# A change to a kernel

A Trainium2 kernel in raw Bass. Each change is traced through the code before it is run; then its result is given, and at the end why.

## The inputs

From the reference program:

~~~python
D_MODEL = 1024
BATCH = 1
SEQ = 1024
DEPTH = 2
GRID_W = 64
CTX_LEN = 256
HEAD_DIM = 64
GROUP_HEADS = 4
GROUP_WIDTH = GROUP_HEADS * HEAD_DIM
N_MIXERS = 4
MIX_WIDTH = N_MIXERS * GROUP_WIDTH
KV_HEADS = 2
KV_GROUPS = GROUP_HEADS // KV_HEADS
KV_WIDTH = KV_HEADS * HEAD_DIM
GDN_CONV = 3
GDN_CHUNK = 64
HGRN_CHUNK = 16
Q_BLOCK = 128
WINDOW = 128
ROPE_THETA = 10000.0
D_FF = 2816
FFN_CONV = 3
N_MOD = 6
EPS = 1e-6
NEG = -1e30
F32 = jnp.float32
IN_SIZES = (
    3 * GROUP_WIDTH,
    GROUP_WIDTH,
    2 * GROUP_HEADS,
    2 * GROUP_HEADS,
    GROUP_WIDTH,
    2 * KV_WIDTH,
    GROUP_WIDTH,
    2 * KV_WIDTH,
    GROUP_WIDTH,
    2 * GROUP_WIDTH,
    GROUP_WIDTH,
    GROUP_WIDTH,
)
IN_WIDTH = sum(IN_SIZES)
kernel_name = 'hybrid_parallel_heads_dit_block'
_drawn_inputs = setup_inputs
def setup_inputs(seed: int = 0) -> dict:
    key = jax.random.key(seed)
    ks = jax.random.split(key, 25)
    def normal(k, shape, scale):
        return jax.random.normal(k, shape, F32) * scale
    def gain(k, shape):
        return 1.0 + 0.05 * jax.random.normal(k, shape, F32)
    dt = jnp.exp(jax.random.uniform(ks[14], (DEPTH, 2, GROUP_HEADS), F32, math.log(1e-3), math.log(1e-1)))
    return {
        'x': normal(ks[0], (BATCH, SEQ, D_MODEL), 1.0),
        'c': normal(ks[1], (BATCH, D_MODEL), 1.0),
        'ctx': normal(ks[2], (BATCH, CTX_LEN, D_MODEL), 1.0),
        'c_ctx': normal(ks[3], (D_MODEL,), 1.0),
        'ada_w': normal(ks[4], (DEPTH, D_MODEL, N_MOD * D_MODEL), D_MODEL ** -0.5),
        'ada_b': normal(ks[5], (DEPTH, N_MOD * D_MODEL), 0.02),
        'norm_pre_mix': gain(ks[6], (DEPTH, D_MODEL)),
        'norm_post_mix': gain(ks[7], (DEPTH, D_MODEL)),
        'norm_pre_ffn': gain(ks[8], (DEPTH, D_MODEL)),
        'norm_post_ffn': gain(ks[9], (DEPTH, D_MODEL)),
        'w_in': normal(ks[10], (DEPTH, D_MODEL, IN_WIDTH), D_MODEL ** -0.5),
        'w_out': normal(ks[11], (DEPTH, MIX_WIDTH, D_MODEL), MIX_WIDTH ** -0.5),
        'gdn_conv_w': normal(ks[12], (DEPTH, GDN_CONV, 3 * GROUP_WIDTH), GDN_CONV ** -0.5),
        'gdn_a_log': jnp.log(jax.random.uniform(ks[13], (DEPTH, 2, GROUP_HEADS), F32, 1.0, 16.0)),
        'gdn_dt_bias': dt + jnp.log(-jnp.expm1(-dt)),
        'gdn_norm': gain(ks[15], (DEPTH, HEAD_DIM)),
        'attn_q_norm': gain(ks[16], (DEPTH, HEAD_DIM)),
        'attn_k_norm': gain(ks[17], (DEPTH, HEAD_DIM)),
        'swa_sink': normal(ks[18], (DEPTH, GROUP_HEADS), 0.5),
        'hgrn_lb_raw': normal(ks[19], (DEPTH, 2, GROUP_WIDTH), 0.5),
        'hgrn_norm': gain(ks[20], (DEPTH, HEAD_DIM)),
        'ffn_w_up': normal(ks[21], (DEPTH, D_MODEL, 2 * D_FF), D_MODEL ** -0.5),
        'ffn_conv_w': normal(ks[22], (DEPTH, FFN_CONV, 2 * D_FF), FFN_CONV ** -0.5),
        'ffn_conv_b': normal(ks[23], (DEPTH, 2 * D_FF), 0.02),
        'ffn_w_down': normal(ks[24], (DEPTH, D_FF, D_MODEL), D_FF ** -0.5),
    }
def setup_inputs(seed=0):
    import zlib
    import numpy as np
    out = dict(_drawn_inputs(seed))
    spreads = {}
    factors = {'gdn_norm': 2.953,
     'attn_q_norm': 8.0,
     'attn_k_norm': 8.0,
     'swa_sink': 59.076,
     'hgrn_lb_raw': 7.213,
     'hgrn_norm': 2.904,
     'ffn_conv_b': 4.096}
    for name, (base, spread) in spreads.items():
        noise = np.random.default_rng([zlib.crc32(name.encode()), seed]).standard_normal(out[name].shape)
        drawn = base * np.exp(spread * noise) if base else spread * noise
        out[name] = jnp.asarray(drawn.astype(out[name].dtype))
    for name, factor in factors.items():
        out[name] = (out[name] * factor).astype(out[name].dtype)
    return out
~~~

## The kernel

This version passes the check below. Parts that the changes do not touch are left out, as marked.

~~~python
from contextlib import ExitStack
import numpy as np
import concourse.bass as bass
from concourse import mybir
ALU = mybir.AluOpType
ACT = mybir.ActivationFunctionType
F32 = mybir.dt.float32
F32R = mybir.dt.float32r
U32 = mybir.dt.uint32
BF16 = mybir.dt.bfloat16
AX_X = mybir.AxisListType.X
P = 128
D_MODEL = 1024
SEQ = 1024
CTX = 256
T = SEQ + CTX
DEPTH = 2
HD = 64
# ... lines 19 to 22 left out
KF = D_FF // P
# ... lines 24 to 28 left out
T_HF, T_HI, T_BK, T_BV, T_CK, T_CV, T_GK, T_GV, T_GQ, T_Z, T_BQ, T_CQ, T_HQ, T_HG, T_BETA = (
# ... lines 30 to 32 left out
N_IN = 27
# ... lines 34 to 38 left out
V_GCONV = V_POST_FFN + KD
V_FCONV = V_GCONV + 18
V_FBIAS = V_FCONV + 3 * 2 * KF
V_GNORM = V_FBIAS + 2 * KF
V_QNORM = V_GNORM + 1
V_KNORM = V_QNORM + 1
V_HNORM = V_KNORM + 1
# ... lines 46 to 48 left out
V_SINK = V_LB + DEPTH * 4
# ... lines 50 to 53 left out
N_BLOCKS = ITEM_START[1] + N_IN * ITEM[1]
# ... lines 55 to 104 left out
class Chip:
    def __init__(self, nc):
        self.nc = nc
        self.count = 0
# ... lines 109 to 114 left out
    def sb(self, stack, name, shape, dt=F32, side=None):
        return stack.enter_context(self.nc.sbuf_tensor(f"{name}_{self.count}", shape, dt, side=side))
# ... lines 117 to 120 left out
    def banks(self, stack, name, n):
        return stack.enter_context(self.nc.psum_tensor(f"{name}_{self.count}", [P, n * 512], F32))
    def sem(self, stack, name):
        return stack.enter_context(self.nc.semaphore(f"{name}_{self.count}"))
    def sems(self, stack, name, n):
        return [self.sem(stack, f"{name}{i}") for i in range(n)]
    def mark(self, name):
        if name not in self.lent:
            if len(self.lent) == len(self.marks):
                self.marks.append(Mark(self.sem(self.whole, f"mark{len(self.marks)}")))
            self.lent[name] = self.marks[len(self.lent)]
        return self.lent[name]
# ... lines 133 to 136 left out
    def vec(self, col, n=1):
        return self.vecs[:, col:col + n]
# ... lines 139 to 144 left out
        self.sem, self.base = sem, 0
    def at(self, n):
        return self.base + n
def load_phase(k, a):
    with k.phase() as st:
        own_a, vecs_dve, diff_act, own_v = (k.sem(st, s) for s in ("own_a", "vecs_dve", "diff_act", "own_v"))
        vecs_in, x_in = k.sem(st, "vecs_in"), k.sem(st, "x_in")
        with k.nc.Block() as block:
# ... lines 153 to 163 left out
            def _(act):
# ... lines 165 to 167 left out
                for l in range(DEPTH):
                    act.activation(k.all_sink[:, l], k.all_vecs[:, l, V_SINK:V_SINK + H], ACT.Copy,
                                   scale=-float(HD ** 0.5))
# ... lines 171 to 220 left out
def row_factor(k, act, own, out, sums, width):
    act.activation(out, sums, ACT.Ln, scale=1.0 / width, bias=k.eps[:, 0:1]).then_inc(own, 1)
    act.wait_ge(own, 1)
    act.sem_inc(own, -1)
    act.activation(out, out, ACT.Exp, scale=-0.5).then_inc(own, 1)
    act.wait_ge(own, 1)
    act.sem_inc(own, -1)
class Norm:
    def __init__(self, k, st, n, m_shift, m_scale, sq, acc, r, ps, spill=None, ada=None):
        self.k, self.n, self.m_shift, self.m_scale = k, n, m_shift, m_scale
        self.sq, self.acc, self.r, self.ps, self.spill, self.ada = sq, acc, r, ps, spill, ada
        self.sq_full, self.sq_free = k.sems(st, "sq_full", 2), k.sems(st, "sq_free", 2)
        self.acc_pe, self.sum_act, self.root_dve = (k.sem(st, s) for s in ("acc_pe", "sum_act", "root_dve"))
        self.scaled, self.hi_dve, self.hi_pool = (k.sem(st, s) for s in ("scaled", "round_dve", "round_pool"))
        self.even_pe, self.odd_pe, self.spilled = k.sem(st, "even_pe"), k.sem(st, "odd_pe"), k.sem(st, "spilled")
        self.own_a, self.own_v, self.own_p = (k.sem(st, s) for s in ("norm_act", "norm_dve", "norm_pool"))
        self.ada_in = [k.mark(f"ada_in{i}") for i in range(KD)]
        self.cond_done, self.ada_done, self.rows_done, self.turned = (
            k.mark(s) for s in ("ada_cond", "ada_done", "ada_rows", "ada_turned"))
    def load_ada(self, eng, first):
        for i in range(first, KD, 2):
            eng.dma_start(self.ada_place(i), self.ada[:, i]).then_inc(self.ada_in[i].sem, 16)
    def close(self):
        if self.ada is not None:
            for m in self.ada_in + self.k.x_tiles:
                m.base += 16
            for m in (self.cond_done, self.ada_done, self.rows_done, self.turned):
                m.base += 1
    def sync(self, sp):
        if self.ada is not None:
            self.load_ada(sp, 0)
        if self.spill is not None:
            sp.dma_start(self.spill, self.k.xT[:, :, :]).then_inc(self.spilled, 16)
    def scalar(self, act, between):
        k, n, r = self.k, self.n, self.r
# ... lines 256 to 261 stand in the diff
            if t >= 2:
                act.wait_ge(self.sq_free[t % 2], 1)
                act.sem_inc(self.sq_free[t % 2], -1)
            act.activation(self.sq[:, t % 2, 0:n], k.xT[:, t, 0:n], ACT.Square).then_inc(self.sq_full[t % 2], 1)
        between()
        act.wait_ge(self.sum_act, 1)
        act.sem_inc(self.sum_act, -1)
        row_factor(k, act, self.own_a, r[:, 0:n], self.ps[:, 0:n], D_MODEL)
        act.sem_inc(self.root_dve, 1)
        if self.ada is not None:
            act.wait_ge(self.ada_done.sem, self.ada_done.at(1))
            for i, place in enumerate(self.ada_sums):
                ins = act.activation(self.ada_rows[:, i, :], place, ACT.Copy)
            ins.then_inc(self.rows_done.sem, 1)
# ... lines 276 to 293 left out
    def vector(self, dve, between):
# ... lines 295 to 324 left out
        dve.wait_ge(self.root_dve, 1)
# ... lines 326 to 376 left out
def split_products(pe, ps, w, rhs, n_k, n, ready=None):
# ... lines 378 to 387 left out
def input_projection_phase(k, a, layer):
    with k.phase() as st:
        w_hi = k.sb(st, "w_hi", [P, 2, KD, P], F32R)
        raw, w_lo = k.twin(st, "w_raw", [P, 2, KD, P])
        out = k.sb(st, "rows", [P, 2, T])
        sq, acc = k.sb(st, "sq", [P, 2, T]), k.sb(st, "acc", [P, T])
        ps = [k.banks(st, f"ps{s}", 3) for s in range(2)]
        w_in, w_free, hi_dve, w_pe = (k.sems(st, s, 2) for s in ("w_in", "w_free", "hi_dve", "w_pe"))
        ps_full, ps_free = k.sems(st, "ps_full", 2), k.sems(st, "ps_free", 2)
        out_free = k.sems(st, "out_free", 2)
        own_a, own_v, mix_in = k.sem(st, "own_a"), k.sem(st, "own_v"), k.sem(st, "mix_in")
        pairs = N_IN // 2
        first_tile = N_IN - 1
        n_own = SEQ if layer == DEPTH - 1 else T
        whole_pairs = T_GQ // 2
# ... lines 403 to 405 left out
        ada_in, ada_free = k.sems(st, "item_in", 2), k.sems(st, "item_free", 2)
# ... lines 407 to 416 left out
        def load(sp, s, tile):
            sp.wait_ge(w_free[s], 1)
            sp.sem_inc(w_free[s], -1)
            sp.dma_start(raw[:, s], a["w_in"][layer, tile]).then_inc(w_in[s], 16)
# ... lines 421 to 424 left out
        def round_weights(act, s):
            act.wait_ge(w_in[s], 16)
            act.sem_inc(w_in[s], -16)
            act.activation(w_hi[:, s], raw[:, s], ACT.Copy).then_inc(own_a, 1)
# ... lines 429 to 431 left out
        def rest_of_weights(dve, s):
            dve.wait_ge(hi_dve[s], 1)
            dve.sem_inc(hi_dve[s], -1)
            dve.tensor_tensor(w_lo[:, s], raw[:, s], w_hi[:, s].bitcast(F32), ALU.subtract).then_inc(own_v, 1)
# ... lines 436 to 443 left out
        def multiply(pe, s, n, ready=None):
            pe.wait_ge(w_pe[s], 1)
            pe.sem_inc(w_pe[s], -1)
# ... lines 447 to 453 stand in the diff
            if next_item is not None:
# ... lines 455 to 461 stand in the diff
            act.dma_start(k.rows[tile][:, 0:n], out[:, s, 0:n]).then_inc(out_free[s], 16)
            if more:
                round_weights(act, s)
        with k.nc.Block() as block:
            @block.sync
            def _(sp):
                norm.sync(sp)
                load(sp, 0, N_IN - 1)
# ... lines 470 to 473 left out
                with sp.Fori(0, pairs - 1) as i:
# ... lines 475 to 515 left out
            def _(act):
# ... lines 517 to 523 left out
                act.activation(k.cact[:, :, :], k.cact[:, :, :], ACT.Silu).then_inc(own_a, 1)
# ... lines 525 to 527 left out
                load_item(act, 0, first_tile)
                collect(act, 0, first_tile, T, next_item=0)
# ... lines 530 to 540 stand in the diff
                    act.wait_ge(ps_free[s], 1)
                    act.sem_inc(ps_free[s], -1)
# ... lines 543 to 545 left out
def residual_phase(k, y, x, n, m_gate, reload=None):
    with k.phase() as st:
        sq = k.sb(st, "sq", [P, 2, T])
        acc = k.sb(st, "acc", [P, T])
        r = k.sb(st, "r", [P, T])
        ps = k.banks(st, "ps", 3)
        sq_full, sq_free = k.sems(st, "sq_full", 2), k.sems(st, "sq_free", 2)
        acc_pe, sum_act, root_dve = (k.sem(st, s) for s in ("acc_pe", "sum_act", "root_dve"))
        own_a, own_v, x_in, scaled = (k.sem(st, s) for s in ("own_a", "own_v", "x_in", "scaled"))
        own_p, x_dve = k.sem(st, "own_p"), k.sem(st, "x_dve")
# ... lines 556 to 561 stand in the diff
                        act.sem_inc(sq_free[t % 2], -1)
                    act.activation(sq[:, t % 2, 0:n], y[:, t, 0:n], ACT.Square).then_inc(sq_full[t % 2], 1)
                act.wait_ge(sum_act, 1)
                act.sem_inc(sum_act, -1)
                row_factor(k, act, own_a, r[:, 0:n], ps[:, 0:n], D_MODEL)
                act.sem_inc(root_dve, 1)
            @block.vector
            def _(dve):
                for t in range(KD):
                    dve.wait_ge(sq_full[t % 2], 1)
                    dve.sem_inc(sq_full[t % 2], -1)
                    if t == 0:
                        ins = dve.tensor_copy(acc[:, 0:n], sq[:, 0, 0:n])
                    else:
                        ins = dve.tensor_tensor(acc[:, 0:n], acc[:, 0:n], sq[:, t % 2, 0:n], ALU.add)
# ... lines 577 to 590 left out
                dve.wait_ge(root_dve, 1)
                dve.sem_inc(root_dve, -1)
# ... lines 593 to 642 left out
def rows_phase(k, jobs, trig=None):
    with k.phase() as st:
        raw = k.sb(st, "raw", [P, 2, T])
        sq = k.sb(st, "sq", [P, 2, T])
        r = k.sb(st, "r", [P, 2, T])
        rot = k.sb(st, "rot", [P, SEQ]) if trig is not None else None
        ps = [k.banks(st, f"ps{s}", 3) for s in range(2)]
        ps_rot = k.banks(st, "ps_rot", 2)
        raw_in, raw_free = k.sems(st, "raw_in", 2), k.sems(st, "raw_free", 2)
        centre_dve, taps_act, y_dve, sq_pe, sum_act, root_dve = (
# ... lines 653 to 656 left out
        own_a, own_v = k.sem(st, "own_a"), k.sem(st, "own_v")
# ... lines 658 to 663 left out
        def scalar_front(act, s, job):
            act.wait_ge(raw_in[s], 16)
            act.sem_inc(raw_in[s], -16)
            if job.taps is not None:
                act.activation(job.dest, raw[:, s, :], ACT.Copy,
                               scale=k.vec(V_GCONV + 6 + job.taps)).then_inc(own_a, 1)
# ... lines 670 to 689 left out
        def scalar_back(act, s, job):
            if job.width is not None:
# ... lines 692 to 695 left out
                act.activation(r[:, s, :], ps[s][:, 0:T], ACT.Sqrt, scale=1.0 / job.width,
                               bias=k.eps[:, 0:1]).then_inc(own_a, 1)
# ... lines 698 to 756 left out
        def tensor_front(pe, s, job):
            if job.width is not None:
                pe.wait_ge(sq_pe, 1)
                pe.sem_inc(sq_pe, -1)
                for lo, w in SEGS:
                    mm = pe.matmul(ps[s][:, lo:lo + w], k.const(C_BLK), sq[:, s, lo:lo + w], start=True, stop=True)
                mm.then_inc(sum_act, 1)
# ... lines 764 to 784 left out
        with k.nc.Block() as block:
            @block.sync
            def _(sp):
                for j, job in enumerate(jobs):
# ... lines 789 to 791 left out
                    sp.dma_start(raw[:, j % 2, :], k.rows[job.tile]).then_inc(raw_in[j % 2], 16)
# ... lines 793 to 805 left out
                    dve.sem_inc(r_free[s], -1)
# ... lines 807 to 874 stand in the diff
        soft = k.sb(st, "soft", [HD, T])
        came, a_dve, v_act, own_a, own_v = (k.sem(st, s) for s in ("came", "a_dve", "v_act", "own_a", "own_v"))
        g = slice(G_ROW, G_ROW + 2 * H)
        with k.nc.Block() as block:
            @block.sync
            def _(sp):
# ... lines 881 to 886 stand in the diff
                act.wait_ge(own_a, 1)
                act.sem_inc(own_a, -1)
                act.sem_inc(a_dve, 1)
# ... lines 890 to 895 stand in the diff
                act.wait_ge(own_a, 1)
                act.sem_inc(own_a, -1)
                act.activation(soft[g, :], soft[g, :], ACT.Ln, bias=1.0).then_inc(own_a, 1)
# ... lines 899 to 925 left out
def gdn_rows_phase(k, qkv):
    with k.phase() as st:
        raw = k.sb(st, "raw", [P, 3, T])
        sq = k.sb(st, "sq", [P, 2, T])
        ps = [k.banks(st, f"ps{s}", 3) for s in range(2)]
        factors = k.sb(st, "factors", [P, 4, T])
        r = [factors[:, j, :] for j in range(4)]
        raw_in = [k.mark(f"conv_in{s}") for s in range(3)]
        centre_done, tap_done, side_done, silu_done, sq_done, sums_done, ln_done, root_done, unit_done = (
# ... lines 935 to 937 left out
        with k.nc.Block() as block:
            @block.sync
            def _(sp):
                for j in range(6):
                    if j >= 3:
                        sp.wait_ge(side_done.sem, side_done.at(2 * (j - 2)))
                    sp.dma_start(raw[:, j % 3, :], k.rows[T_GDN[j]]).then_inc(raw_in[j % 3].sem, 16)
            @block.scalar
            def _(act):
                def centre(j):
                    act.wait_ge(raw_in[j % 3].sem, raw_in[j % 3].at(16 * (j // 3 + 1)))
                    act.activation(qkv[:, j, :], raw[:, j % 3, :], ACT.Copy, scale=k.vec(V_GCONV + 6 + j))\
                        .then_inc(centre_done.sem, 1)
                def silu(j):
                    act.wait_ge(side_done.sem, side_done.at(2 * j + 2))
                    act.activation(qkv[:, j, :], qkv[:, j, :], ACT.Silu).then_inc(silu_done.sem, 1)
# ... lines 954 to 1008 left out
def gdn_mixer_phase(k, qkv, bg_rows, out, with_ctx):
    with k.phase() as st:
# ... lines 1011 to 1031 left out
        after = k.sb(st, "after", [P, 2, NT, H])
# ... lines 1033 to 1066 left out
        w_done, w_copied, masks_done = mk("w_done"), mk("w_copied"), mk("masks_done")
# ... lines 1068 to 1108 left out
        with k.nc.Block() as block:
# ... lines 1110 to 1414 left out
            def _(act):
# ... lines 1416 to 1478 left out
                def key_solve(i):
# ... lines 1480 to 1484 left out
                    act.activation(wtn[:, :, :, :].rearrange("q d a t -> q (d a t)"), DT[:, :], ACT.Copy,
                                   scale=-1.0).then_inc(w_copied.sem, 1)
# ... lines 1487 to 1512 left out
            def _(dve):
                def prologue():
# ... lines 1515 to 1523 left out
                    for n in range(1, batches, 2):
# ... lines 1525 to 1527 left out
                        shape = "q c h f -> q (c h f)" if n < 5 else "q c r a f -> q (c r a f)"
# ... lines 1529 to 1746 left out
        for ms, n in ((g_done, 1), (kk_done, 1), (nm_done, 1), (attn_done, 1), (nbd_done, 1), (m0_done, 1), (t0_done, 1),
# ... lines 1748 to 1750 left out
            for m in ms:
                m.base += n * steps
        for m in o_begun + o_done:
            m.base += outs_before(steps)
        for m in state_done:
            m.base += 2 * steps + 1
def gdn_group(k, with_ctx):
    with k.phase() as st:
        qkv = k.sb(st, "qkv", [P, 6, T])
        bg_rows = k.sb(st, "bg", [P, T])
# ... lines 1761 to 1767 stand in the diff
        chunks = 2 * NT
        row = chunks * P + HD
        raw = k.sb(st, "raw", [P, 2, T])
        kk = k.sb(st, "kk", [P, 2, 2, T])
# ... lines 1772 to 1779 left out
        states = [t.rearrange("q d (j m) -> q d j m", m=HD) for t in (raw[:, :, :], q)]
        pairs = [k.banks(st, f"pair{s}", 2) for s in range(3)]
# ... lines 1782 to 1784 left out
        blocks = NT if with_ctx else SEQ // P
        n = blocks * P
# ... lines 1787 to 1794 stand in the diff
            k.mark(m) for m in ("dve_merged act_merged turn_done turn_taken add_done tots_done chunk_part gathered out_done "
                             "out_added").split())
        state_done = [k.mark(f"state_done{d}") for d in both]
        def keys_of(a, d):
            return kk[:, a, d, :].rearrange("q (c m) -> q c m", m=HD)
# ... lines 1800 to 1848 left out
        def wait_products(eng, a, l, g):
            eng.wait_ge(lv_done.sem, lv_done.at(lv_order.index((a, l, g)) + 1))
# ... lines 1851 to 1878 stand in the diff
                        w = 4 if g < 2 else 2
                        act.wait_ge(turn_done.sem, turn_done.at(m + 1))
                        act.activation(place[:, 4 * g:4 * g + w, :],
                                       turned[m % 2][:, 0:w * P].rearrange("q (c m) -> q c m", m=P), ACT.Copy)\
                            .then_inc(turn_taken.sem, 1)
                def gather(a, l):
                    for g in both:
# ... lines 1886 to 1888 left out
                        else:
                            act.wait_ge(rows_done.sem, rows_done.at(2 * a + 2))
# ... lines 1891 to 1893 left out
                        for d in both:
                            ins = act.activation(side(into[:, first:first + 10], l, d),
                                                 side(keys_of(a, d)[:, first:first + 10], l, d), ACT.Copy)
                        ins.then_inc(gathered.sem, 1)
                def widest(a):
                    for g, (c0, w) in enumerate(groups):
# ... lines 1900 to 1903 left out
                        for r in both:
                            for x in both:
                                keys = slice(HD * r + 32 * x, HD * r + 32 * x + 32)
# ... lines 1907 to 1922 stand in the diff
                widest(0)
# ... lines 1924 to 1933 left out
            def _(dve):
                def rows(a):
# ... lines 1936 to 1949 stand in the diff
                    ins.then_inc(started.sem, 1)
                    dve.tensor_tensor(o[:, a, 0:n], kk[:, a, 0, 0:n], kk[:, a, 1, 0:n], ALU.add).then_inc(diag_in.sem, 1)
                    dve.wait_ge(diag_in.sem, diag_in.at(2 * a + 1))
                    dve.tensor_tensor(o[:, a, 0:n], o[:, a, 0:n], q[:, a, 0:n], ALU.mult).then_inc(diag_in.sem, 1)
                def diagonal(a):
                    for e, (lo, w) in enumerate(widths):
                        dve.wait_ge(diag_done.sem, diag_done.at(len(widths) * a + e + 1))
                        dve.wait_ge(v_in.sem, v_in.at(16 * (a + 1)))
                        dve.tensor_tensor(o[:, a, lo:lo + w], place_of("diag", a, e)[:, 0:w], v[:, a, lo:lo + w], ALU.mult)\
                            .then_inc(diag_read.sem, 1)
                def scale_queries(a, l, g):
                    first, last = 10 * g, min(10 * g + 10, 2 * blocks)
# ... lines 1962 to 2007 left out
                dve.memset(attn[:, :, :, :, :], 0.0).then_inc(clear_done.sem, 1)
# ... lines 2009 to 2011 left out
                ins.then_inc(masks_done.sem, 1)
                rows(0)
                start(0)
                diagonal(0)
                dve.wait_ge(clear_done.sem, clear_done.at(1))
                dve.wait_ge(masks_done.sem, masks_done.at(1))
                merge(0, 0)
                merge(0, 1)
                merge(0, 2)
# ... lines 2021 to 2027 stand in the diff
                for l in (3, 4):
# ... lines 2029 to 2033 left out
                dve.wait_ge(zero_done.sem, zero_done.at(1))
# ... lines 2035 to 2047 left out
            def _(pool):
                def scale(a, l, g):
# ... lines 2050 to 2063 left out
                for a in range(2):
                    pool.wait_ge(rows_done.sem, rows_done.at(2 * a + 2))
# ... lines 2066 to 2074 left out
            def _(pe):
# ... lines 2076 to 2103 left out
                def turns(first, src):
                    for g in range(3):
                        m = first + g
                        if m >= 2:
                            pe.wait_ge(turn_taken.sem, turn_taken.at(m - 1))
                        for c in range(4 * g, min(4 * g + 4, NT)):
                            mm = pe.transpose(turned[m % 2][:, (c - 4 * g) * P:(c - 4 * g + 1) * P], src(c), k.const(C_IDENT))
                        mm.then_inc(turn_done.sem, 1)
                def values(a):
                    pe.wait_ge(v_in.sem, v_in.at(16 * (a + 1)))
                    turns(3 * a, lambda c: v[:, a, c * P:(c + 1) * P])
                def keys(a, d):
                    pe.wait_ge(step_done.sem, step_done.at(steps_of(a, PAIRS - 1, 1)))
                    turns(6 + 6 * a + 3 * d, lambda c: kk[:, a, d, c * P:(c + 1) * P])
                def additions(a, d, g):
# ... lines 2119 to 2179 left out
                    for d in both:
                        additions(1, d, g)
# ... lines 2182 to 2189 stand in the diff
            m.base += count
        for m in state_done:
            m.base += 38
def hgrn_group(k, with_ctx):
# ... lines 2194 to 2200 stand in the diff
        ps = [k.banks(st, f"ps{s}", 3) for s in range(2)]
        ps_rot = k.banks(st, "ps_rot", 2)
        raw = [k.oT[:, i, :] for i in (0, 1, 4, 5)]
        squares = k.sb(st, "squares", [P, 2, T])
        sq = [squares[:, i, :] for i in range(2)]
        r = [k.oT[:, 2, :], k.oT[:, 3, :], squares[:, 1, :]]
        raw_in = [k.mark(f"raw_in{j}") for j in range(4)]
        sq_done, sums_done, ln_done, root_done, y_done = (
            k.mark(n) for n in ("sq_done", "sums_done", "ln_done", "root_done", "y_done"))
        rot_done, rot_taken, cos_done, roped, vt_done, vo_done = (
            k.mark(n) for n in ("rot_done", "rot_taken", "cos_done", "roped", "vt_done", "vo_done"))
        hi_done, lo_dve, lo_pool, dup_in, zero_done = (
            k.mark(n) for n in ("hi_done", "lo_dve", "lo_pool", "dup_in", "zero_done"))
        cos, sin = table[:, 3 * P:3 * P + SEQ], table[:, 3 * P + SEQ:]
# ... lines 2215 to 2217 left out
        with k.nc.Block() as block:
            @block.sync
            def _(sp):
                for j in range(4):
                    sp.dma_start(raw[j], k.rows[tiles[j]]).then_inc(raw_in[j].sem, 16)
# ... lines 2223 to 2232 left out
            def _(act):
                def square(j):
                    act.wait_ge(raw_in[j].sem, raw_in[j].at(16))
                    if j == 2:
                        act.wait_ge(sums_done.sem, sums_done.at(1))
                    act.activation(sq[j % 2], raw[j], ACT.Square).then_inc(sq_done.sem, 1)
                def factor(j):
                    act.wait_ge(sums_done.sem, sums_done.at(min(j + 2, 3) if j == 2 else j + 1))
                    act.activation(r[j], ps[j % 2][:, 0:T], ACT.Ln, scale=1.0 / HD, bias=k.eps[:, 0:1])\
                        .then_inc(ln_done.sem, 1)
                    act.wait_ge(ln_done.sem, ln_done.at(j + 1))
                    act.activation(r[j], r[j], ACT.Exp, scale=-0.5).then_inc(root_done.sem, 1)
# ... lines 2245 to 2253 left out
                for g in range(2):
                    act.activation(VO[:, g, :, 0:HD],
                                   ps[1][:, 0:T].rearrange("p (c f) -> p c f", f=P)[:, :, HD * g:HD * (g + 1)],
                                   ACT.Copy).then_inc(vo_done.sem, 1)
                act.wait_ge(roped.sem, roped.at(1))
                for g in range(2):
                    act.activation(KA[own_rows[g], g, :], raw[0][own_rows[g], :], ACT.Copy).then_inc(hi_done.sem, 1)
# ... lines 2261 to 2391 left out
def attention_phase(k, QA, QB, KA, KB, VO, oT_tile, window, table, with_ctx):
    with k.phase() as st:
# ... lines 2394 to 2407 left out
        count = len(blocks)
        first_unit = [sum(len(b.units) for b in blocks[:n]) for n in range(count + 1)]
        scale = HD ** -0.5
# ... lines 2411 to 2428 left out
        with k.nc.Block() as block:
# ... lines 2430 to 2504 left out
            def _(act):
# ... lines 2506 to 2513 left out
                def rows(n):
# ... lines 2515 to 2520 left out
                    if window:
                        if n >= 3:
                            act.wait_ge(den_done.sem, den_done.at(n - 2))
                        for e, h in enumerate(b.heads):
                            at = slice(e * b.width, (e + 1) * b.width)
                            ins = act.activation(sinks[HD:P, n % 3, at], mrow[o:o + HD, at], ACT.Exp,
                                                 scale=scale, bias=k.vecs[o:o + HD, V_SINK + h:V_SINK + h + 1])
# ... lines 2528 to 2645 left out
    def mark(self, name):
        return self.k.mark(name)
# ... lines 2648 to 2740 left out
        at = 256 * (s % 2)
# ... lines 2742 to 2753 left out
        act.activation(self.factor2_of(s), self.factor2_of(s), ACT.Exp, scale=-0.5).then_inc(r2_done.sem, 1)
# ... lines 2755 to 2786 left out
def segment_products(pe, place, w, rhs, cols, n_k, wait=None):
# ... lines 2788 to 2794 left out
def mix_out_ffn_phase(k, a, layer, n):
    with k.phase() as st:
# ... lines 2797 to 2810 left out
        ps = [k.banks(st, f"ps{s}", 3) for s in range(2)]
        spare = k.banks(st, "spare", 2)
        sums = [spare[:, 0:512], spare[:, 512:1024]]
        def over(name, shape, offset, dt=F32):
# ... lines 2815 to 2876 left out
        def sync_group(sp, j, first=False, last=False):
# ... lines 2878 to 2949 left out
        def centre(act, j, u, s):
# ... lines 2951 to 2959 left out
            act.activation(y[:, s, 0:n], ps[s][:, 0:n], ACT.Identity, scale=k.taps[:, s, 1:2],
                           bias=k.taps[:, s, 3:4]).then_inc(own["act"], 1)
# ... lines 2962 to 2964 left out
        def scalar_group(act, j, parity, first=False, last=False):
            for u in range(FG):
                more = u == 0 or not last
# ... lines 2968 to 3074 left out
        with k.nc.Block() as block:
# ... lines 3076 to 3101 left out
            def _(pe):
# ... lines 3103 to 3117 left out
                with pe.Fori(0, N_FG // 2) as i:
# ... lines 3119 to 3123 left out
            def _(act):
                def round_o(s, t):
                    act.activation(k.hi[:, t, cols(s)], k.oT[:, t, cols(s)], ACT.Copy).then_inc(o_hi_done.sem, 1)
                def evict(i):
                    s, p, t = instances[i]
                    act.wait_ge(out_done.sem, out_done.at(i + 1))
                    if s >= 2:
# ... lines 3131 to 3136 stand in the diff
                    evict(i)
                    if p == 1:
# ... lines 3139 to 3283 left out
        for m, count in ((w_hi_done, len(loads)), (w_lo_done, len(loads)), (o_hi_done, end), (o_lo_done, end),
                         (out_done, end), (evicted, end), (spilled, 16 * (last + 1))):
# ... lines 3286 to 3295 left out
def build(nc, a):
    k = Chip(nc)
    with ExitStack() as st:
        k.whole = st
        k.rows = nc.dram_tensor("rows", (N_IN, P, T), F32).ap()
# ... lines 3301 to 3305 left out
        k.eps = k.sb(st, "eps", [P, 1])
# ... lines 3307 to 3315 left out
        for layer in range(DEPTH):
            with_ctx = layer < DEPTH - 1
# ... lines 3318 to 3340 left out
def layouts(x, c, ctx, c_ctx, ada_w, ada_b, norm_pre_mix, norm_post_mix, norm_pre_ffn, norm_post_ffn,
# ... lines 3342 to 3349 left out
    ada = np.asarray(ada_w).transpose(0, 2, 1).reshape(-1, P, D_MODEL)
    ada = np.concatenate([ada, np.zeros((N_BLOCKS - len(ada), P, D_MODEL), ada.dtype)])
# ... lines 3352 to 3363 left out
        for at in (0, 512):
# ... lines 3365 to 3371 left out
        for col, vec in ((V_PRE_MIX, norm_pre_mix), (V_POST_MIX, norm_post_mix), (V_PRE_FFN, norm_pre_ffn),
                         (V_POST_FFN, norm_post_ffn)):
# ... lines 3374 to 3377 left out
        for col, vec in ((V_GNORM, gdn_norm), (V_QNORM, attn_q_norm), (V_KNORM, attn_k_norm), (V_HNORM, hgrn_norm)):
# ... lines 3379 to 3403 left out
~~~

## The check

Each version is built for the chip and then run in the instruction-level simulator with its race detector on. The run must end, and the outputs must be finite and agree with the reference within bounds. A version can fail by a data race, a semaphore race, a deadlock, NaN or inf, wrong values, a read of memory that it has not written, or a refusal by the build. The simulator fills memory that was never written with NaN and refuses most reads of bytes that still belong to an earlier tile. The race detector takes semaphore waits and drains, with what follows from them, as order. Queue order serves between TensorE's matmuls and transposes, except in the row-tile case below; on another engine it does not order a compute instruction's write after an earlier compute instruction's read, whatever the distance. It also counts as data races, when nothing orders them, two engines on one PSUM bank and 32-partition quadrant, reads included; two matmuls from different row tiles of one tiling mode into one bank and quadrant; and two Pool instructions in which different Q7 cores both read or both write the same 16 partitions, the cores being counted from each operand's start partition. A wait on an engine's compute instruction covers its earlier compute instructions. Most reads of SBUF or PSUM bytes last written under another tensor's name are refused, padding included.

## Change 1, to the kernel above

~~~diff
--- before.py
+++ after.py
@@ -256,6 +256,9 @@
         if self.ada is not None:
             self.load_ada(act, 1)
             act.activation(k.cond[:, :, :], k.cond[:, :, :], ACT.Silu).then_inc(self.cond_done.sem, 1)
+            act.preload_act_table_set("natural_log_exp_and_others")
+        if self.ada is None:
+            act.preload_act_table_set("natural_log_exp_and_others")
         for t in range(KD):
             if self.ada is not None:
                 act.wait_ge(k.x_tiles[t].sem, k.x_tiles[t].at(16))
@@ -447,7 +450,7 @@
             pe.wait_ge(ps_free[s], 1)
             pe.sem_inc(ps_free[s], -1)
             split_products(pe, ps[s], (w_hi[:, s], w_lo[:, s]), (k.hi, k.lo), KD, n, ready).then_inc(ps_full[s], 1)
-        def collect(act, s, tile, n, more=True, next_item=None):
+        def collect(act, s, tile, n, more=True, next_item=None, func=ACT.Copy):
             act.wait_ge(ps_full[s], 1)
             act.sem_inc(ps_full[s], -1)
             act.sem_inc(w_free[s], 1)
@@ -455,7 +458,7 @@
                 load_item(act, 1 - s, next_item)
             act.wait_ge(out_free[s], 16)
             act.sem_inc(out_free[s], -16)
-            act.activation(out[:, s, 0:n], ps[s][:, 0:n], ACT.Copy).then_inc(own_a, 1)
+            act.activation(out[:, s, 0:n], ps[s][:, 0:n], func).then_inc(own_a, 1)
             act.wait_ge(own_a, 1)
             act.sem_inc(own_a, -1)
             act.sem_inc(ps_free[s], 1)
@@ -530,11 +533,11 @@
                 with act.Fori(0, whole_pairs) as i:
                     collect(act, 1, i * 2, T, next_item=i * 2 + 1)
                     collect(act, 0, i * 2 + 1, T, next_item=i * 2 + 2)
-                with act.Fori(0, pairs - whole_pairs - 1) as i:
-                    collect(act, 1, i * 2 + T_GQ, n_own, next_item=i * 2 + (T_GQ + 1))
-                    collect(act, 0, i * 2 + (T_GQ + 1), n_own, next_item=i * 2 + (T_GQ + 2))
-                collect(act, 1, N_IN - 3, n_own, more=False, next_item=N_IN - 2)
-                collect(act, 0, N_IN - 2, n_own, more=False)
+                for tile in range(T_GQ, N_IN - 3):
+                    func = ACT.Silu if tile in (T_Z, T_Z + 1, T_HQ, T_HQ + 1) else ACT.Copy
+                    collect(act, 1 - tile % 2, tile, n_own, next_item=tile + 1, func=func)
+                collect(act, 1, T_HG, n_own, more=False, next_item=T_HG + 1, func=ACT.Silu)
+                collect(act, 0, T_HG + 1, n_own, more=False, func=ACT.Silu)
                 for s in range(2):
                     act.wait_ge(w_free[s], 1)
                     act.sem_inc(w_free[s], -1)
@@ -556,6 +559,7 @@
         with k.nc.Block() as block:
             @block.scalar
             def _(act):
+                act.preload_act_table_set("natural_log_exp_and_others")
                 for t in range(KD):
                     if t >= 2:
                         act.wait_ge(sq_free[t % 2], 1)
@@ -807,68 +811,54 @@
             @block.tensor
             def _(pe):
                 in_steps(lambda s, job: tensor_front(pe, s, job), lambda s, job: tensor_back(pe, s, job))
-def gate_phase(k, pairs, oT_tile, z_tile, gain_col, n):
+def gate_phase(k, o, oT_tile, z_tile, gain_col, n):
     with k.phase() as st:
         z = k.sb(st, "z", [P, 2, T])
         sq = k.sb(st, "sq", [P, 2, T])
         r = k.sb(st, "r", [P, 2, T])
+        gated = k.sb(st, "gated", [P, 2, T])
         ps = [k.banks(st, f"ps{s}", 3) for s in range(2)]
-        z_in = k.sems(st, "z_in", 2)
-        o_act, sq_pe, sum_act, root_dve = (k.sem(st, s) for s in ("o_act", "sq_pe", "sum_act", "root_dve"))
-        own_a, own_v = k.sem(st, "own_a"), k.sem(st, "own_v")
+        z_in, sq_done, sum_done, ln_done, root_done, gain_done, gated_done, closed = (
+            k.mark(m) for m in "z_in sq_done sum_done ln_done root_done gain_done gated_done closed".split())
         with k.nc.Block() as block:
             @block.sync
             def _(sp):
                 for s in range(2):
-                    sp.dma_start(z[:, s, 0:n], k.rows[z_tile + s][:, 0:n]).then_inc(z_in[s], 16)
+                    sp.dma_start(z[:, s, 0:n], k.rows[z_tile + s][:, 0:n]).then_inc(z_in.sem, 16)
+                sp.wait_ge(z_in.sem, z_in.at(32))
             @block.scalar
             def _(act):
                 for s in range(2):
-                    act.wait_ge(z_in[s], 16)
-                    act.sem_inc(z_in[s], -16)
-                    act.activation(z[:, s, 0:n], z[:, s, 0:n], ACT.Silu).then_inc(own_a, 1)
-                    act.wait_ge(own_a, 1)
-                    act.sem_inc(own_a, -1)
+                    act.activation(sq[:, s, 0:n], o[:, s, 0:n], ACT.Square).then_inc(sq_done.sem, 1)
+                act.preload_act_table_set("natural_log_exp_and_others")
                 for s in range(2):
-                    if pairs.shape[1] == 2:
-                        act.wait_ge(o_act, 1)
-                        act.sem_inc(o_act, -1)
-                    act.activation(sq[:, s, 0:n], pairs[:, 0, s, 0:n], ACT.Square).then_inc(own_a, 1)
-                    act.wait_ge(own_a, 1)
-                    act.sem_inc(own_a, -1)
-                    act.sem_inc(sq_pe, 1)
-                for s in range(2):
-                    act.wait_ge(sum_act, 1)
-                    act.sem_inc(sum_act, -1)
-                    row_factor(k, act, own_a, r[:, s, 0:n], ps[s][:, 0:n], HD)
-                    act.sem_inc(root_dve, 1)
+                    act.wait_ge(sum_done.sem, sum_done.at(s + 1))
+                    act.activation(r[:, s, 0:n], ps[s][:, 0:n], ACT.Ln, scale=1.0 / HD, bias=k.eps[:, 0:1]).then_inc(ln_done.sem, 1)
+                    act.wait_ge(ln_done.sem, ln_done.at(s + 1))
+                    act.activation(r[:, s, 0:n], r[:, s, 0:n], ACT.Exp, scale=-0.5).then_inc(root_done.sem, 1)
             @block.tensor
             def _(pe):
                 for s in range(2):
-                    pe.wait_ge(sq_pe, 1)
-                    pe.sem_inc(sq_pe, -1)
+                    pe.wait_ge(sq_done.sem, sq_done.at(s + 1))
                     for lo, w in SEGS[0:2 if n == SEQ else 3]:
                         mm = pe.matmul(ps[s][:, lo:lo + w], k.const(C_BLK), sq[:, s, lo:lo + w], start=True, stop=True)
-                    mm.then_inc(sum_act, 1)
+                    mm.then_inc(sum_done.sem, 1)
             @block.vector
             def _(dve):
-                for s in range(2 if pairs.shape[1] == 2 else 0):
-                    dve.tensor_tensor(pairs[:, 0, s, :], pairs[:, 0, s, :], pairs[:, 1, s, :], ALU.add)\
-                        .then_inc(own_v, 1)
-                    dve.wait_ge(own_v, 1)
-                    dve.sem_inc(own_v, -1)
-                    dve.sem_inc(o_act, 1)
                 for s in range(2):
-                    dve.wait_ge(root_dve, 1)
-                    dve.sem_inc(root_dve, -1)
-                    dve.scalar_tensor_tensor(pairs[:, 0, s, 0:n], pairs[:, 0, s, 0:n], k.vec(gain_col),
-                                             r[:, s, 0:n], ALU.mult, ALU.mult).then_inc(own_v, 1)
-                    dve.wait_ge(own_v, 1)
-                    dve.sem_inc(own_v, -1)
-                    dve.tensor_tensor(k.oT[:, oT_tile + s, 0:n], pairs[:, 0, s, 0:n], z[:, s, 0:n], ALU.mult)\
-                        .then_inc(own_v, 1)
-                    dve.wait_ge(own_v, 1)
-                    dve.sem_inc(own_v, -1)
+                    dve.tensor_scalar(gated[:, s, 0:n], o[:, s, 0:n], k.vec(gain_col), None, ALU.mult).then_inc(gain_done.sem, 1)
+                dve.wait_ge(z_in.sem, z_in.at(32))
+                for s in range(2):
+                    dve.wait_ge(gain_done.sem, gain_done.at(s + 1))
+                    dve.tensor_tensor(gated[:, s, 0:n], gated[:, s, 0:n], z[:, s, 0:n], ALU.mult).then_inc(gated_done.sem, 1)
+                for s in range(2):
+                    dve.wait_ge(gated_done.sem, gated_done.at(s + 1))
+                    dve.wait_ge(root_done.sem, root_done.at(s + 1))
+                    dve.tensor_tensor(k.oT[:, oT_tile + s, 0:n], gated[:, s, 0:n], r[:, s, 0:n], ALU.mult).then_inc(closed.sem, 1)
+                dve.wait_ge(closed.sem, closed.at(2))
+        for m in (sq_done, sum_done, ln_done, root_done, gain_done, gated_done, closed):
+            m.base += 2
+        z_in.base += 32
 def decay_rows_phase(k, bg):
     with k.phase() as st:
         lin = k.sb(st, "lin", [HD, T])
@@ -881,6 +871,7 @@
                 sp.dma_start(bg[:, :], k.rows[T_BETA][0:HD]).then_inc(came, 16)
             @block.scalar
             def _(act):
+                act.preload_act_table(ACT.Sigmoid)
                 act.wait_ge(came, 16)
                 act.sem_inc(came, -16)
                 act.activation(lin[g, :], bg[g, :], ACT.Identity, bias=k.vecs[g, V_DTB:V_DTB + 1]).then_inc(own_a, 1)
@@ -890,6 +881,7 @@
                 act.activation(bg[0:2 * H, :], bg[0:2 * H, :], ACT.Sigmoid).then_inc(own_a, 1)
                 act.wait_ge(own_a, 1)
                 act.sem_inc(own_a, -1)
+                act.preload_act_table_set("natural_log_exp_and_others")
                 act.wait_ge(v_act, 1)
                 act.sem_inc(v_act, -1)
                 act.activation(soft[g, :], soft[g, :], ACT.Exp).then_inc(own_a, 1)
@@ -1761,7 +1753,7 @@
         decay_rows_phase(k, bg_rows[0:HD, :])
         gdn_rows_phase(k, qkv)
         gdn_mixer_phase(k, qkv, bg_rows, k.oT[:, 0:2, :], with_ctx)
-    gate_phase(k, k.oT[:, 0:2, :].unsqueeze(1), 0, T_Z, V_GNORM, T if with_ctx else SEQ)
+    gate_phase(k, k.oT[:, 0:2, :], 0, T_Z, V_GNORM, T if with_ctx else SEQ)
 def hgrn_mixer_phase(k, o, with_ctx):
     with k.phase() as st:
         f, q, v = k.oT[:, 0:4, :], k.oT[:, 4:6, :], k.oT[:, 6:8, :]
@@ -1787,8 +1779,8 @@
         groups = [(0, 5), (5, blocks - 5)]
         widths = [(0, 1024)] + ([(1024, n - 1024)] if n > 1024 else [])
         raw_in = [k.mark(f"raw_in{s}") for s in both]
-        v_in, sig_done, rows_done, clear_done, masks_done, zero_done = (
-            k.mark(m) for m in "v_in sig_done rows_done clear_done masks_done zero_done".split())
+        v_in, q_in, sig_done, rows_done, clear_done, masks_done, zero_done = (
+            k.mark(m) for m in "v_in q_in sig_done rows_done clear_done masks_done zero_done".split())
         diag_in, started, queries_scaled, diag_done, diag_read, step_done, lv_done = (
             k.mark(m) for m in "diag_in started queries_scaled diag_done diag_read step_done lv_done".split())
         dve_merged, act_merged, turn_done, turn_taken, add_done, tots_done, chunk_part, gathered, out_done, out_added = (
@@ -1851,28 +1843,21 @@
         with k.nc.Block() as block:
             @block.sync
             def _(sp):
-                order_in = [T_HF + 2 * d + a for a in range(2) for d in range(2)]
-                order_in = [order_in[0], order_in[1], T_HQ, order_in[2], order_in[3], T_HQ + 1]
                 for a in range(2):
-                    for e in range(3):
-                        j = 3 * a + e
-                        if j >= 2:
-                            sp.wait_ge(sig_done.sem, sig_done.at(j - 1))
-                        sp.dma_start(raw[:, j % 2, :], k.rows[order_in[j]]).then_inc(raw_in[j % 2].sem, 16)
-                        if e == 1:
-                            sp.dma_start(v[:, a, :], k.rows[T_HI + a]).then_inc(v_in.sem, 16)
+                    for d in range(2):
+                        if a:
+                            sp.wait_ge(sig_done.sem, sig_done.at(d + 1))
+                        sp.dma_start(raw[:, d, :], k.rows[T_HF + 2 * d + a]).then_inc(raw_in[d].sem, 16)
+                    sp.dma_start(q[:, a, :], k.rows[T_HQ + a]).then_inc(q_in.sem, 16)
+                    sp.dma_start(v[:, a, :], k.rows[T_HI + a]).then_inc(v_in.sem, 16)
                 sp.wait_ge(v_in.sem, v_in.at(32))
             @block.scalar
             def _(act):
                 def gates(a, d):
-                    j, u = 3 * a + d, 2 * d + a
-                    act.wait_ge(raw_in[j % 2].sem, raw_in[j % 2].at(16 * (j // 2 + 1)))
-                    act.activation(f[:, u, :], raw[:, j % 2, :], ACT.Sigmoid)
-                    act.activation(kk[:, a, d, :], raw[:, j % 2, :], ACT.Sigmoid, scale=-1.0).then_inc(sig_done.sem, 1)
-                def query(a):
-                    j = 3 * a + 2
-                    act.wait_ge(raw_in[j % 2].sem, raw_in[j % 2].at(16 * (j // 2 + 1)))
-                    act.activation(q[:, a, :], raw[:, j % 2, :], ACT.Silu).then_inc(sig_done.sem, 1)
+                    u = 2 * d + a
+                    act.wait_ge(raw_in[d].sem, raw_in[d].at(16 * (a + 1)))
+                    act.activation(f[:, u, :], raw[:, d, :], ACT.Sigmoid)
+                    act.activation(kk[:, a, d, :], raw[:, d, :], ACT.Sigmoid, scale=-1.0).then_inc(sig_done.sem, 1)
                 def turns(first, place):
                     for g in range(3):
                         m = first + g
@@ -1907,16 +1892,15 @@
                                 cols = slice(32 * (1 - x), 32 * (1 - x) + 32)
                                 ins = act.activation(attn[keys, a, :, c0:c0 + w, cols], src[keys, :, :, cols], ACT.Copy)
                         ins.then_inc(act_merged.sem, 1)
+                act.preload_act_table(ACT.Sigmoid)
                 for d in both:
                     gates(0, d)
-                query(0)
                 turns(0, vt[:, 0])
                 gather(0, 0)
                 gates(1, 0)
                 gather(0, 1)
                 gates(1, 1)
                 gather(0, 2)
-                query(1)
                 turns(3, vt[:, 1])
                 for l in (3, 4, 5):
                     gather(0, l)
@@ -1936,14 +1920,14 @@
                     for d in both:
                         u = 2 * d + a
                         one_less = k.lb[:, 4 + u:5 + u]
-                        dve.wait_ge(sig_done.sem, sig_done.at(3 * a + d + 1))
+                        dve.wait_ge(sig_done.sem, sig_done.at(2 * a + d + 1))
                         dve.tensor_scalar(kk[:, a, d, :], kk[:, a, d, :], one_less, None, ALU.mult)
                         dve.tensor_scalar(f[:, u, :], f[:, u, :], one_less, k.lb[:, u:u + 1], ALU.mult, ALU.add)\
                             .then_inc(rows_done.sem, 1)
                 def start(a):
                     by_chunk = "q (c m) -> q c m"
                     dve.wait_ge(rows_done.sem, rows_done.at(2 * a + 2))
-                    dve.wait_ge(sig_done.sem, sig_done.at(3 * a + 3))
+                    dve.wait_ge(q_in.sem, q_in.at(16 * (a + 1)))
                     for d in both:
                         ins = dve.tensor_tensor(queries_of(a, d), q[:, a, :].rearrange(by_chunk, m=HD),
                                                 f[:, 2 * d + a, :].rearrange(by_chunk, m=HD), ALU.mult)
@@ -2021,7 +2005,7 @@
                 rows(1)
                 start(1)
                 diagonal(1)
-                dve.wait_ge(sig_done.sem, sig_done.at(6))
+                dve.wait_ge(sig_done.sem, sig_done.at(4))
                 for a in range(2):
                     ins = dve.memset(states[a][:, :, 0, :], 0.0)
                 ins.then_inc(zero_done.sem, 1)
@@ -2182,8 +2166,8 @@
                 for g in both:
                     output(1, g)
         for m in raw_in:
-            m.base += 48
-        for m, count in ((v_in, 32), (sig_done, 6), (rows_done, 4), (clear_done, 1), (masks_done, 1), (zero_done, 1),
+            m.base += 32
+        for m, count in ((v_in, 32), (q_in, 32), (sig_done, 4), (rows_done, 4), (clear_done, 1), (masks_done, 1), (zero_done, 1),
                          (diag_in, 4), (started, 2), (queries_scaled, 24), (diag_done, 2 * len(widths)), (diag_read, 2 * len(widths)),
                          (step_done, 24), (lv_done, 24), (dve_merged, 20), (act_merged, 4), (turn_done, 18),
                          (turn_taken, 18), (add_done, 8), (tots_done, 12), (chunk_part, 4), (gathered, 24), (out_done, 4), (out_added, 4)):
@@ -2194,7 +2178,7 @@
     with k.phase() as st:
         o = k.sb(st, "mixed_h", [P, 1, 2, T])
         hgrn_mixer_phase(k, o[:, 0], with_ctx)
-        gate_phase(k, o, 6, T_HG, V_HNORM, T if with_ctx else SEQ)
+        gate_phase(k, o[:, 0], 6, T_HG, V_HNORM, T if with_ctx else SEQ)
 def attention_rows_phase(k, tiles, normed, table, QA, QB, KA, KB, VO):
     with k.phase() as st:
         rot = k.sb(st, "rot", [P, 2, SEQ])
@@ -3131,6 +3115,7 @@
                         act.wait_ge(x_added.sem, x_added.at(8 * s - 8))
                     act.activation(mixed[s % 2][:, t, 0:segs[s][1]], place_of(i), ACT.Copy).then_inc(evicted.sem, 1)
                     ref.square1(act, s, p, place_of(i))
+                act.preload_act_table_set("natural_log_exp_and_others")
                 for t in tiles:
                     round_o(0, t)
                 for i, (s, p, t) in enumerate(instances):
~~~

### Trace

1. Hunks in order.
   - Norm.scalar, residual, mix_out: `preload_act_table_set` is added on ACT.
   - collect: gains `func`. The ACT `Fori` over tiles from T_GQ is unrolled, and Z, HQ and HG tiles leave as Silu.
   - gate_phase: takes `o` of shape [P,2,T]. A new SBUF tile `gated` appears, marks replace its semaphores, and its Silu goes.
   - decay_rows: two preloads.
   - gdn_group and hgrn_group: new call arguments.
   - hgrn_mixer: `q` is loaded by DMA under the new mark `q_in`. `query` goes, sig_done falls from 6 to 4, and each raw_in from 48 to 32.

2. Does the unrolled loop match the counts of the other engines? N_IN = 27 gives pairs = 13. The tile names in order, with the input widths, put T_GQ at 14, so whole_pairs = 7. Z is then 16, 17; BQ 18, 19; CQ 20, 21; HQ 22, 23; HG 24, 25; BETA 26.
   - The old loop made 13 - 7 - 1 = 5 trips: tiles 14 (slot 1) and 15 (slot 0), up to 22 and 23.
   - The new `range(14, 24)` with slot `1 - tile % 2` gives tile 14 slot 1 next 15, tile 19 slot 0 next 20, tile 23 slot 0 next 24.
   - The tail is T_HG = 24 = N_IN-3 on slot 1 and 25 on slot 0, both `more=False`.
   
   Ten collects replace ten collects, with the same w_free, out_free, ps_free and load_item steps. Integer tiles were already passed to collect, as in `collect(act, 0, first_tile, T, next_item=0)`.

3. Is a Silu out of PSUM legal? ScalarE reads PSUM, and the destination `out[:, s, 0:n]` is fp32 SBUF. Only `func` differs, so operands and waits stand.

4. Is Silu now applied once to each affected row? The gate drops `act.activation(z..., ACT.Silu)` and `query` drops its own. T_Z goes to the GDN gate, T_HG to the HGRN gate, T_HQ to the HGRN mixer. The attention tiles BQ and CQ keep Copy. No printed line reads Z, HG or HQ elsewhere.

5. Columns in the last layer: n_own is 1024, yet `q[:, a, :]` loads all 1280 columns. Columns 1024..1279 of the DRAM rows were written by layer 0 with n_own = T and Silu applied. Earlier the raw value was loaded and then put through Silu, so those columns hold the same finite numbers. They are written memory.

6. gate_phase waits. The removed o_act path ran only when `pairs.shape[1] == 2`; both old callers passed size 1 there, so no addition is lost.
   - PE waits sq_done 1, 2. ACT waits sum_done 1, 2, then ln_done 1, 2 before the in-place Exp.
   - DVE waits z_in 32, and gain_done 1, 2 before the in-place multiply by z; gated_done and root_done 1, 2 before the oT write.
   
   z_in has two DMAs, but the only waits are for the full 32, so a mixed partial count cannot release a reader early.

7. Does writing oT hurt in the GDN call, where `o` is `k.oT[:, 0:2, :]` and the output is tiles 0 and 1? The write to tile s follows two reads of it. DVE's gain read: `dve.wait_ge(gain_done.sem, gain_done.at(s + 1))` is met before it. ACT's Square: sq_done s+1 releases PE, sum_done releases Ln, and root_done s+1 is waited by DVE. Both orders rest on waits, not on queue order.

8. PSUM in the gate: ps[0] and ps[1] have three banks each. While ACT reads ps[0], PE may write ps[1], in other banks. With n = SEQ, two segments cover 1024 columns, exactly what Ln reads; with n = T, three cover 1280. No unwritten column is read.

9. Space and ends: `gated` adds 2*1280*4 = 10,240 bytes per partition. Four such tiles make 40,960, and with mixed_h 51,200. The mixer phase under the same mixed_h holds raw 10,240 and kk 20,480 plus many more, so the gate is not the peak there. The GDN gate runs after the inner qkv phase has closed. At phase end DVE waits closed 2 and SP waits z_in 32. Bases rise by 2 for seven marks and by 32 for z_in, matching the increments.

10. HGRN raw slots: SP loads raw[0], raw[1], q[0], v[0]. It then waits sig_done 1 and reloads raw[0], waits sig_done 2 and reloads raw[1], then q[1], v[1]. sig_done sits on the second Sigmoid of each pair, so both ACT reads of the slot are covered. ACT waits raw_in[d] 16 and then 32; the second load is issued only after the first was consumed. Total 32 each.

11. sig_done numbering: gates(0,0)=1, (0,1)=2, (1,0)=3, (1,1)=4. `rows` waits 2a+d+1, giving 1, 2, 3, 4. The memset of `states` (raw and q) waits 4, which frees raw. For q, DVE's own reads carry `started` and `diag_in`; diagonal(1) before the memset waits diag_done, whose PE side waits are left out and not altered by the diff. The old sig_done 6 covered an ACT write of q; its replacement, the DMA write, is covered by q_in 32 in start(1).

12. Could `q_in.at(16)` be met by mixed increments? q[1] is issued after sig_done 2, which depends on raw loads issued before q[0]. So q[0]'s landing is not established at that point. The Trainium skill's DMA page warns that two DMAs in flight on one semaphore can fill a count early, and it gives no completion order on one queue. This is a real exposure on silicon. Both increments come from the same SP queue. The earlier `v_in` had waits of 16 with v[1] issued after sig_done 3, and no wait on v[0] in between on SP. That version passed, which suggests but does not prove that the check accepts this pattern. In practice two Sigmoids over 1280 elements follow the raw arrivals before q[1] is issued, so q[0] has normally landed. The suspicion stays open as the main risk.

13. Deadlock: turns(0) needs v[0], issued before any SP wait. start(0) needs q[0], likewise. q[1] needs only sig_done 2, produced from the first raw loads. No cycle shows.

14. Preloads read no tensor. They change only the active table, and every Ln, Exp, Sigmoid and Silu keeps its own operands and waits. Whether the builder still places a load for later Silu is not printed; the skill says the compiler back end puts a load before each activation that needs one.

15. Weighing: slots, counts, bases, overlaps and values all close on printed lines. The riskiest new access is DVE's read of q[0] on q_in 16. `dve.wait_ge(q_in.sem, q_in.at(16 * (a + 1)))` guards it, with the reservation of step 12. A semaphore race there is the likeliest failure, but a pass is the more probable result.

Verdict before the run: it passes the check (chance of passing: 77 in 100).

### Result

The version failed with a semaphore race.

~~~text
SemaphoreRace: SP (I-1456) increments semaphore 155:mark2_3 from 32 to 48 and is not ordered after PE (I-2157)'s wait for it >= 32, which can be met by SP (I-1450) (incremented it to 32) and also by this update: on hardware the wait may pass after either.
~~~

## Trying a fix

The SP update I-1456 (32 to 48) is unordered after PE I-2157's wait for >= 32. In `hgrn_mixer_phase` the third mark taken is likely `v_in`, after two `raw_in`; a base of 16 and the six-instruction distance from I-1450 fit its two loads. `values(0)` on PE waits `v_in.at(16)`. The change lets SP issue v[1] after `sig_done` 2, which proves only that the first raw loads landed; before, `sig_done` 3 also needed the T_HQ load issued behind v[0]. So v[1] can add counts while v[0] is incomplete. Step 12 saw this for `q_in` but leaned on the old `v_in`. A repair can order each second increment after its first. Two SP waits on 16 before q[1] and v[1] do so for every reader.

~~~diff
--- before.py
+++ after.py
@@ -1849,4 +1849,7 @@
                             sp.wait_ge(sig_done.sem, sig_done.at(d + 1))
                         sp.dma_start(raw[:, d, :], k.rows[T_HF + 2 * d + a]).then_inc(raw_in[d].sem, 16)
+                    if a:
+                        sp.wait_ge(q_in.sem, q_in.at(16))
+                        sp.wait_ge(v_in.sem, v_in.at(16))
                     sp.dma_start(q[:, a, :], k.rows[T_HQ + a]).then_inc(q_in.sem, 16)
                     sp.dma_start(v[:, a, :], k.rows[T_HI + a]).then_inc(v_in.sem, 16)
~~~

The second `q_in` and `v_in` increments now follow the full counts of q[0] and v[0], so a wait for 16 can no longer be met by a mixture. Those loads are issued before any SP wait, so no deadlock arises, and totals and bases stay. The remaining risk is a hidden fault: `sig_done` 4 no longer covers `gather(0, 2)` before the memset of `states`, and the rewritten gate phase has many new waits, likely not reached in this run. Chance of passing: 82 in 100.

The patched version passed the check.

The run confirms that the two SP waits close the reported race, and that `sig_done` 4 and the new gate waits pass the check; the patched version was not run on a chip. The patch cures the fault. It gives up issuing q[1] and v[1] while q[0] or v[0] is in flight, and q[1] also waits for v[0], which `q_in` does not need. No run tested the `q_in` wait alone.

## Why change 1 failed

An increment that a `>=` wait did not count is safe when it is ordered after that wait, or after the increments that the wait counted. This is the check's rule. Before the change, the old `sig_done` 3 likely gave the second order. It came from `query(0)`, whose load SP issued behind v[0], and the Trainium skill's DMA page says that a semaphore increment lands after every earlier write of its SDMA engine. Both loads are 128-partition tiles on 16 engines.

A chip could be harmed: the same page records stale reads when two DMAs in flight share a semaphore, because early engine completions of the later one fill the count. PE could transpose stale `v`; this was not run on a chip.

The trace in hindsight. Step 12 went wrong. It saw the hazard for `q_in` and kept it open as the main risk, but discounted it because "The earlier `v_in` had waits of 16 with v[1] issued after sig_done 3, and no wait on v[0] in between on SP." It did not ask what `sig_done` 3 stood for: a load issued behind v[0], whose completion ordered v[1] without any wait on `v_in`. That this is what satisfied the checker is likely, not shown. The step's claim of no completion order also missed the per-engine rule.

Removing `query` turned that gate into `sig_done` 2, so `v_in`, whose count and waits the change left as they were, became newly exposed. "Normally landed" is timing, not order. Step 15 then named DVE's read of `q[0]` as the riskiest access, passing over PE's wait on `v_in`, the one reported. Its statement that the counts close holds for the totals, but not for the waits for 16 on `v_in` and `q_in`, which a mixture of two loads could meet. `q_in` had the same fault in the failing version; the message does not name it, and the patched version orders it too.

To carry over. When a change removes a load or step whose completion signal paced later DMAs, re-derive for every semaphore shared by several DMAs, the untouched ones included, whether the next load is still ordered after the previous one's landing or its wait. Estimated elapsed time does not close that question.
